# Moving the last gate chunk of the input projection into the normalisation stage, with the weight-chunk numbering of the projection stage shifted by one

A Trainium2 kernel in raw Bass, reviewed for correctness before it was run.

## The reference

~~~python
import jax, jax.numpy as jnp
from jax import lax
import numpy as np
D_MODEL = 1024
BATCH = 1
SEQ = 1024
DEPTH = 1
N_HEADS = 8
HEAD_DIM = 64
ATTN_WIDTH = N_HEADS * HEAD_DIM
DILATED_PATTERNS = ((128, 1), (512, 4), (2048, 16))
ATTN_BLOCK = 128
POOL_WINDOWS = (2, 4, 8, 16)
N_POOL_GROUPS = len(POOL_WINDOWS)
POOL_GROUP_DIM = 128
POOL_WIDTH = N_POOL_GROUPS * POOL_GROUP_DIM
N_BRANCHES = 2
IN_PROJ_WIDTH = 3 * ATTN_WIDTH + POOL_WIDTH + N_BRANCHES * D_MODEL
N_EXPERT_GROUPS = 4
EXPERTS_PER_GROUP = 8
N_EXPERTS = N_EXPERT_GROUPS * EXPERTS_PER_GROUP
TOP_K = 2
EXPERT_HIDDEN = 512
MOE_BLOCK = 128
RMS_EPS = 1e-6
NEG_INF = -1e30
kernel_name = "hybrid_dilated_attn_pool_hmoe"
def _rmsnorm(x, g):
    xf = x.astype(jnp.float32)
    y = xf * lax.rsqrt(jnp.mean(xf * xf, axis=-1, keepdims=True) + RMS_EPS)
    return (y * g.astype(jnp.float32)).astype(x.dtype)
def _dilated_branch(q, k, v, window, dilation):
    b_, h_, s_, e_ = q.shape
    steps = window // dilation
    span = dilation * ATTN_BLOCK
    s_pad = -(-s_ // span) * span
    n_strided = s_pad // dilation
    n_blk = n_strided // ATTN_BLOCK
    def to_blocks(t):
        t = jnp.pad(t, ((0, 0), (0, 0), (0, s_pad - s_), (0, 0)))
        t = t.reshape(b_, h_, n_strided, dilation, e_).transpose(0, 1, 3, 2, 4)
        return t.reshape(b_, h_, dilation, n_blk, ATTN_BLOCK, e_)
    def with_prev(t):
        prev = jnp.pad(t, ((0, 0), (0, 0), (0, 0), (1, 0), (0, 0), (0, 0)))[:, :, :, :-1]
        return jnp.concatenate([prev, t], axis=4)
    qb = to_blocks(q)
    kk = with_prev(to_blocks(k))
    vv = with_prev(to_blocks(v))
    s = jnp.einsum('bhcnqe,bhcnke->bhcnqk', qb, kk) * (HEAD_DIM ** -0.5)
    qi = jnp.arange(ATTN_BLOCK)[:, None]
    kj = jnp.arange(2 * ATTN_BLOCK)[None, :]
    dist = ATTN_BLOCK + qi - kj
    blk = jnp.arange(n_blk)[:, None, None]
    valid = (dist >= 0) & (dist <= steps) & (blk * ATTN_BLOCK - ATTN_BLOCK + kj >= 0)
    s = jnp.where(valid, s, NEG_INF)
    lse = jax.nn.logsumexp(s, axis=-1)
    p = jnp.exp(s - lse[..., None])
    o = jnp.einsum('bhcnqk,bhcnke->bhcnqe', p, vv)
    o = o.reshape(b_, h_, dilation, n_strided, e_).transpose(0, 1, 3, 2, 4).reshape(b_, h_, s_pad, e_)
    lse = lse.reshape(b_, h_, dilation, n_strided).transpose(0, 1, 3, 2).reshape(b_, h_, s_pad)
    return o[:, :, :s_], lse[:, :, :s_]
def _dilated_attention(q, k, v):
    outs, lses = [], []
    for window, dilation in DILATED_PATTERNS:
        o, l = _dilated_branch(q, k, v, window, dilation)
        outs.append(o)
        lses.append(l)
    wts = jax.nn.softmax(jnp.stack(lses, axis=0), axis=0)
    return jnp.einsum('gbhs,gbhse->bhse', wts, jnp.stack(outs, axis=0))
def _pool_mixer(u, w_mix, scale):
    b_, s_, _ = u.shape
    ug = u.reshape(b_, s_, N_POOL_GROUPS, POOL_GROUP_DIM).astype(jnp.float32)
    cs = jnp.cumsum(ug, axis=1)
    pos = jnp.arange(s_)
    outs = []
    for gi, w in enumerate(POOL_WINDOWS):
        c = cs[:, :, gi]
        lower = jnp.pad(c, ((0, 0), (w, 0), (0, 0)))[:, :s_]
        cnt = jnp.minimum(pos + 1, w).astype(jnp.float32)[None, :, None]
        outs.append((c - lower) / cnt - ug[:, :, gi])
    pooled = jnp.stack(outs, axis=2)
    mixed = jnp.einsum('bsgc,gcd->bsgd', pooled, w_mix.astype(jnp.float32))
    return (mixed.reshape(b_, s_, POOL_WIDTH) * scale.astype(jnp.float32)).astype(u.dtype)
def _hier_moe(h, w_rg, b_rg, w_re, b_re, w_gate, w_up, w_down):
    b_, s_, d_ = h.shape
    n_tok = b_ * s_
    hf = h.reshape(n_tok, d_)
    g_logits = jnp.dot(hf, w_rg).astype(jnp.float32) + b_rg.astype(jnp.float32)
    g_prob = jax.nn.softmax(g_logits, axis=-1)
    g_sel = jnp.argmax(g_logits, axis=-1).astype(jnp.int32)
    g_gate = jnp.take_along_axis(g_prob, g_sel[:, None], axis=1)[:, 0]
    e_logits_all = jnp.einsum('nd,gde->nge', hf, w_re).astype(jnp.float32) + b_re.astype(jnp.float32)
    e_logits = jnp.take_along_axis(e_logits_all, g_sel[:, None, None], axis=1)[:, 0]
    e_prob = jax.nn.softmax(e_logits, axis=-1)
    top_p, top_i = lax.top_k(e_prob, TOP_K)
    top_p = top_p / jnp.sum(top_p, axis=-1, keepdims=True)
    gate = g_gate[:, None] * top_p
    expert_id = g_sel[:, None] * EXPERTS_PER_GROUP + top_i.astype(jnp.int32)
    n_assign = n_tok * TOP_K
    e_flat = expert_id.reshape(n_assign)
    tok_flat = jnp.repeat(jnp.arange(n_tok, dtype=jnp.int32), TOP_K)
    w_flat = gate.reshape(n_assign)
    order = jnp.argsort(e_flat)
    e_s, tok_s, w_s = e_flat[order], tok_flat[order], w_flat[order]
    counts = jnp.bincount(e_flat, length=N_EXPERTS).astype(jnp.int32)
    start = jnp.cumsum(counts) - counts
    padded = (counts + MOE_BLOCK - 1) // MOE_BLOCK * MOE_BLOCK
    pend = jnp.cumsum(padded)
    pstart = pend - padded
    dest = pstart[e_s] + (jnp.arange(n_assign, dtype=jnp.int32) - start[e_s])
    buf_len = n_assign + N_EXPERTS * MOE_BLOCK
    n_blocks = buf_len // MOE_BLOCK
    buf_tok = jnp.full((buf_len,), n_tok, jnp.int32).at[dest].set(tok_s)
    buf_w = jnp.zeros((buf_len,), jnp.float32).at[dest].set(w_s)
    block_start = jnp.arange(n_blocks, dtype=jnp.int32) * MOE_BLOCK
    block_expert = jnp.minimum(jnp.searchsorted(pend, block_start, side='right'), N_EXPERTS - 1).astype(jnp.int32)
    x_rows = jnp.concatenate([hf, jnp.zeros((1, d_), hf.dtype)], axis=0)[buf_tok]
    x_rows = x_rows.reshape(n_blocks, MOE_BLOCK, d_)
    def expert_block(args):
        xb, e = args
        a = xb @ w_gate[e]
        bb = xb @ w_up[e]
        return (jax.nn.silu(a) * bb) @ w_down[e]
    y_rows = lax.map(expert_block, (x_rows, block_expert)).reshape(buf_len, d_)
    y = jnp.zeros((n_tok + 1, d_), jnp.float32).at[buf_tok].add(y_rows.astype(jnp.float32) * buf_w[:, None])
    return y[:n_tok].reshape(b_, s_, d_).astype(h.dtype)
def setup_inputs(seed: int = 0) -> dict:
    key = jax.random.key(seed)
    ks = jax.random.split(key, 18)
    f32 = jnp.float32
    nrm = lambda k, shape, scale: (jax.random.normal(k, shape, f32) * scale)
    return {
        "x": jax.random.normal(ks[0], (BATCH, SEQ, D_MODEL), f32),
        "norm1_g": 1.0 + nrm(ks[1], (DEPTH, D_MODEL), 0.02),
        "w_in": nrm(ks[2], (DEPTH, D_MODEL, IN_PROJ_WIDTH), D_MODEL ** -0.5),
        "q_norm_g": 1.0 + nrm(ks[3], (DEPTH, HEAD_DIM), 0.02),
        "k_norm_g": 1.0 + nrm(ks[4], (DEPTH, HEAD_DIM), 0.02),
        "w_attn_out": nrm(ks[5], (DEPTH, ATTN_WIDTH, D_MODEL), ATTN_WIDTH ** -0.5),
        "w_pool_mix": nrm(ks[6], (DEPTH, N_POOL_GROUPS, POOL_GROUP_DIM, POOL_GROUP_DIM), POOL_GROUP_DIM ** -0.5),
        "pool_scale": 1.0 + nrm(ks[7], (DEPTH, POOL_WIDTH), 0.1),
        "w_pool_out": nrm(ks[8], (DEPTH, POOL_WIDTH, D_MODEL), POOL_WIDTH ** -0.5),
        "w_o": nrm(ks[9], (DEPTH, D_MODEL, D_MODEL), D_MODEL ** -0.5),
        "norm2_g": 1.0 + nrm(ks[10], (DEPTH, D_MODEL), 0.02),
        "w_router_group": nrm(ks[11], (DEPTH, D_MODEL, N_EXPERT_GROUPS), D_MODEL ** -0.5),
        "b_router_group": nrm(ks[12], (DEPTH, N_EXPERT_GROUPS), 0.01),
        "w_router_expert": nrm(ks[13], (DEPTH, N_EXPERT_GROUPS, D_MODEL, EXPERTS_PER_GROUP), D_MODEL ** -0.5),
        "b_router_expert": nrm(ks[14], (DEPTH, N_EXPERT_GROUPS, EXPERTS_PER_GROUP), 0.01),
        "w_exp_gate": nrm(ks[15], (DEPTH, N_EXPERTS, D_MODEL, EXPERT_HIDDEN), D_MODEL ** -0.5),
        "w_exp_up": nrm(ks[16], (DEPTH, N_EXPERTS, D_MODEL, EXPERT_HIDDEN), D_MODEL ** -0.5),
        "w_exp_down": nrm(ks[17], (DEPTH, N_EXPERTS, EXPERT_HIDDEN, D_MODEL), EXPERT_HIDDEN ** -0.5),
    }
def reference(x, norm1_g, w_in, q_norm_g, k_norm_g, w_attn_out, w_pool_mix, pool_scale, w_pool_out,
              w_o, norm2_g, w_router_group, b_router_group, w_router_expert, b_router_expert,
              w_exp_gate, w_exp_up, w_exp_down):
    b_, s_, d_ = x.shape
    splits = [ATTN_WIDTH, 2 * ATTN_WIDTH, 3 * ATTN_WIDTH, 3 * ATTN_WIDTH + POOL_WIDTH,
              3 * ATTN_WIDTH + POOL_WIDTH + D_MODEL]
    for layer in range(DEPTH):
        h = _rmsnorm(x, norm1_g[layer])
        proj = h @ w_in[layer]
        q, k, v, u, gate_a, gate_p = jnp.split(proj, splits, axis=-1)
        q = _rmsnorm(q.reshape(b_, s_, N_HEADS, HEAD_DIM), q_norm_g[layer])
        k = _rmsnorm(k.reshape(b_, s_, N_HEADS, HEAD_DIM), k_norm_g[layer])
        v = v.reshape(b_, s_, N_HEADS, HEAD_DIM)
        q, k, v = (t.transpose(0, 2, 1, 3).astype(jnp.float32) for t in (q, k, v))
        attn = _dilated_attention(q, k, v).transpose(0, 2, 1, 3).reshape(b_, s_, ATTN_WIDTH).astype(x.dtype)
        y_a = attn @ w_attn_out[layer]
        y_p = _pool_mixer(u, w_pool_mix[layer], pool_scale[layer]) @ w_pool_out[layer]
        merged = jax.nn.sigmoid(gate_a) * y_a + jax.nn.sigmoid(gate_p) * y_p
        x = x + merged @ w_o[layer]
        h2 = _rmsnorm(x, norm2_g[layer])
        x = x + _hier_moe(h2, w_router_group[layer], b_router_group[layer], w_router_expert[layer],
                          b_router_expert[layer], w_exp_gate[layer], w_exp_up[layer], w_exp_down[layer])
    return x
_drawn_inputs = setup_inputs
def setup_inputs(seed=0):
    import zlib
    import numpy as np
    out = dict(_drawn_inputs(seed))
    spreads = {}
    factors = {'q_norm_g': 8.0, 'k_norm_g': 8.0, 'b_router_group': 7.117, 'b_router_expert': 3.977}
    for name, (base, spread) in spreads.items():
        noise = np.random.default_rng([zlib.crc32(name.encode()), seed]).standard_normal(out[name].shape)
        drawn = base * np.exp(spread * noise) if base else spread * noise
        out[name] = __import__('jax').numpy.asarray(drawn.astype(out[name].dtype))
    for name, factor in factors.items():
        out[name] = (out[name] * factor).astype(out[name].dtype)
    return out
~~~

## The kernel before

This version passed the check below.

Parts that the change does not touch are left out, as marked.

~~~python
from contextlib import ExitStack
import numpy as np
import concourse.bass as bass
from concourse import mybir
P = 128
ALU = mybir.AluOpType
ACT = mybir.ActivationFunctionType
AX_X = mybir.AxisListType.X
F32 = mybir.dt.float32
F32R = mybir.dt.float32r
I32 = mybir.dt.int32
U32 = mybir.dt.uint32
D = 1024
S = 1024
KC = D // P
TT = S // P
HD = 64
NH = 8
AW = NH * HD
PG = 4
WIN = (2, 4, 8, 16)
NW = 512
DILATED = ((128, 1), (512, 4), (2048, 16))
NG, NE = 4, 8
E = NG * NE
FH = 512
FC = FH // P
NR = NG + E
EPS = 1e-6
MASKED = -1e30
MOST = 16
NB = E + MOST
PAD = max(WIN)
C_ID, C_TRI, C_ONE = 0, P, 2 * P
C_CNT = 3 * P
C_D4 = C_CNT + PG * PAD
C_D8 = C_D4 + NG
C_EID = C_D8 + NE
C_TH = C_EID + E
C_TOK = C_TH + MOST
C_LOG = C_TOK + TT
C_IOTA = C_LOG + S
C_ALL = C_IOTA + P
# ... lines 44 to 66 left out
class Chain:
    def __init__(self, eng, sem, base=0):
        self.eng, self.sem, self.n = eng, sem, base
    def __call__(self, ins):
        self.n = self.n + 1
        ins.then_inc(self.sem, 1)
        self.eng.wait_ge(self.sem, self.n)
def three_passes(nc, out, a_hi, a_lo, b_hi, b_lo, first, last):
    nc.tensor.matmul(out, a_hi, b_hi, start=first, stop=False)
    nc.tensor.matmul(out, a_lo, b_hi, start=False, stop=False)
    return nc.tensor.matmul(out, a_hi, b_lo, start=False, stop=last)
class Scope:
    def __init__(self, nc, ctx, stage):
        self.nc, self.ctx, self.stage = nc, ctx, stage
    def sb(self, name, shape, dt=F32):
        return self.ctx.enter_context(self.nc.sbuf_tensor(f"{self.stage}_{name}", shape, dt))
    def ps(self, name, shape, dt=F32):
        return self.ctx.enter_context(self.nc.psum_tensor(f"{self.stage}_{name}_ps", shape, dt))
    def sem(self, name):
        return self.ctx.enter_context(self.nc.semaphore(f"{self.stage}_{name}"))
    def sems(self, name, n):
        return [self.sem(f"{name}{i}") for i in range(n)]
class SplitWeights:
    def __init__(self, nc, ctx, w_in):
        m = Scope(nc, ctx, "w_in")
        self.nc = nc
        self.QT, self.SL = 4, KC // 4
        self.raw = m.sb("raw", [P, 2, self.SL, NW])
        self.hi = m.sb("hi", [P, 2, KC, NW], F32R)
        self.lo = m.sb("lo", [P, 2, KC, NW], F32R)
        self.loaded = m.sems("loaded", 2)
        self.hi_done, self.lo_done = m.sem("hi_done"), m.sem("lo_done")
        self.rows = w_in[0].rearrange("(k p) n -> p k n", p=P)
    def load(self, sp, c, q, col):
        wait(sp, self.lo_done, c * self.QT + q - 1)
        sp.dma_start(self.raw[:, q % 2], self.rows[:, q * self.SL:(q + 1) * self.SL, bass.ds(col, NW)]
                     ).then_inc(self.loaded[q % 2], 16)
    def upper(self, act, c, q):
        act.wait_ge(self.loaded[q % 2], c * 32 + 16 * (q // 2 + 1))
        self.nc.scalar.copy(self.hi[:, c % 2, q * self.SL:(q + 1) * self.SL, :], self.raw[:, q % 2]
                            ).then_inc(self.hi_done, 1)
    def lower(self, eng, c, q):
        eng.wait_ge(self.hi_done, c * self.QT + q + 1)
        eng.tensor_tensor(self.lo[:, c % 2, q * self.SL:(q + 1) * self.SL, :], self.raw[:, q % 2],
                          self.hi[:, c % 2, q * self.SL:(q + 1) * self.SL, :].bitcast(F32),
                          ALU.subtract).then_inc(self.lo_done, 1)
def norm_and_transpose(nc, x, norm1_g, consts, w, h_hi, h_lo):
    with ExitStack() as ctx:
        m = Scope(nc, ctx, "norm")
        xs = m.sb("x", [P, TT, D])
        g = m.sb("g", [P, D])
        ident = m.sb("ident", [P, P])
        squares = m.sb("squares", [P, D])
        ssq = m.sb("ssq", [P, TT])
        var = m.sb("var", [P, TT])
        dev = m.sb("dev", [P, TT])
        rstd = m.sb("rstd", [P, TT])
        h = m.sb("h", [P, 2, D])
        turned = [m.ps(f"turned{b}", [P, KC, P]) for b in range(2)]
        x_loaded = m.sems("x_loaded", TT)
        g_loaded, id_loaded = m.sem("g_loaded"), m.sem("id_loaded")
        summed, var_done, dev_done = m.sem("summed"), m.sem("var_done"), m.sem("dev_done")
        rstd_done, scaled = m.sem("rstd_done"), m.sem("scaled")
        transposed, hi_done, lo_done = m.sem("transposed"), m.sem("hi_done"), m.sem("lo_done")
        half = TT // 2
        block = ctx.enter_context(nc.Block())
        @block.sync
        def _(sp):
            for t in range(TT):
                sp.dma_start(xs[:, t, :], x[0, t * P:(t + 1) * P, :]).then_inc(x_loaded[t], 16)
                if t == 0:
                    sp.dma_start(ident[:], consts[:, C_ID:C_ID + P]).then_inc(id_loaded, 16)
                    sp.dma_start(g[:], norm1_g[0:1, :].to_broadcast([P, D])).then_inc(g_loaded, 16)
            for q in range(w.QT):
                w.load(sp, 0, q, 3 * AW)
        @block.gpsimd
        def _(pool):
            for q in range(w.QT):
                w.lower(pool, 0, q)
        @block.scalar
        def _(act):
            def sums(b):
                for t in range(b * half, (b + 1) * half):
                    act.wait_ge(x_loaded[t], 16)
                    wait(act, summed, t)
                    nc.scalar.activation(squares[:], xs[:, t, :], ACT.Square,
                                         accum_out=ssq[:, t:t + 1]).then_inc(summed, 1)
            def root(b):
                act.wait_ge(var_done, b + 1)
                nc.scalar.activation(dev[:, b * half:(b + 1) * half], var[:, b * half:(b + 1) * half],
                                     ACT.Sqrt).then_inc(dev_done, 1)
            def upper(t):
                act.wait_ge(transposed, t + 1)
                nc.scalar.copy(h_hi[:, :, t * P:(t + 1) * P], turned[t % 2][:]).then_inc(hi_done, 1)
            sums(0)
            root(0)
            sums(1)
            root(1)
            for t in range(TT):
                upper(t)
                if t % 2:
                    w.upper(act, 0, t // 2)
        @block.vector
        def _(dve):
            def scale(b):
                r = slice(b * half, (b + 1) * half)
                dve.wait_ge(summed, (b + 1) * half)
                nc.vector.tensor_scalar(var[:, r], ssq[:, r], 1.0 / D, EPS, ALU.mult, ALU.add).then_inc(var_done, 1)
                dve.wait_ge(dev_done, b + 1)
                nc.vector.reciprocal(rstd[:, r], dev[:, r]).then_inc(rstd_done, 1)
                dve.wait_ge(rstd_done, b + 1)
            def apply(t):
                wait(dve, transposed, t - 1)
                nc.vector.scalar_tensor_tensor(out=h[:, t % 2, :], in0=xs[:, t, :], scalar=rstd[:, t:t + 1],
                                               in1=g[:], op0=ALU.mult, op1=ALU.mult).then_inc(scaled, 1)
            def lower(t):
                dve.wait_ge(hi_done, t + 1)
                nc.vector.tensor_tensor(h_lo[:, :, t * P:(t + 1) * P], turned[t % 2][:],
                                        h_hi[:, :, t * P:(t + 1) * P].bitcast(F32),
                                        ALU.subtract).then_inc(lo_done, 1)
            scale(0)
            dve.wait_ge(g_loaded, 16)
            for t in range(TT):
                apply(t)
                if t == 1:
                    scale(1)
                if t >= 1:
                    lower(t - 1)
            lower(TT - 1)
        @block.tensor
        def _(pe):
            pe.wait_ge(id_loaded, 16)
            for t in range(TT):
                pe.wait_ge(scaled, t + 1)
                wait(pe, lo_done, t - 1)
                for k in range(KC):
                    last = nc.tensor.transpose(turned[t % 2][:, k, :], h[:, t % 2, k * P:(k + 1) * P], ident[:])
                last.then_inc(transposed, 1)
def project(nc, w, h_hi, h_lo, qkv, rqk, u_dram, gates_dram):
    with ExitStack() as ctx:
        m = Scope(nc, ctx, "proj")
        CH = 8
        QT, SL, w_hi, w_lo = w.QT, w.SL, w.hi, w.lo
        staged = m.sb("staged", [P, 2, NW])
        sq = m.sb("sq", [P, 4 * AW])
        ssq = m.sb("ssq", [P, 2 * TT * NH])
        var = m.sb("var", [P, 2 * TT * NH])
        dev = m.sb("dev", [P, 2 * TT * NH])
        acc = [m.ps(f"acc{b}", [P, NW]) for b in range(4)]
        projected, evacuated = m.sem("projected"), m.sem("evacuated")
        stored = m.sems("stored", 2)
        var_done, dev_done, chain = m.sem("var_done"), m.sem("dev_done"), m.sem("chain")
        block = ctx.enter_context(nc.Block())
        @block.sync
        def _(sp):
            def load(c, col):
                for q in range(QT):
                    w.load(sp, c, q, col)
            with sp.Fori(1, 4) as c:
                load(c, c * NW - NW)
            with sp.Fori(4, CH) as c:
                load(c, c * NW)
        @block.scalar
        def _(act):
            def upper(c, q):
                if not isinstance(c, int) or c >= 2:
                    act.wait_ge(projected, c * 8 - 8)
                w.upper(act, c, q)
            def to_dram(c, t, dst, func, n):
                act.wait_ge(projected, c * 8 + t + 1)
                wait(act, stored[t % 2], n * 16)
                nc.scalar.activation(staged[:, t % 2, :], acc[t % 4][:], func).then_inc(evacuated, 1)
                act.wait_ge(evacuated, c * 8 + t + 1)
                act.dma_start(dst, staged[:, t % 2, :]).then_inc(stored[t % 2], 16)
            def split_next(c, t):
                if t % 2:
                    upper(c + 1, t // 2)
            def gate_chunk(c, more):
                for t in range(TT):
                    to_dram(c, t, gates_dram[t * P:(t + 1) * P, bass.ds(c * NW - 4 * NW, NW)],
                            ACT.Sigmoid, c * 4 - 12 + t // 2)
                    if more:
                        split_next(c, t)
            for t in range(TT):
                g, half = divmod(t, 2)
                to_dram(0, t, u_dram[g, :, half * NW:(half + 1) * NW], ACT.Copy, t // 2)
                if t % 2:
                    upper(1, t // 2)
            with act.Fori(1, 4) as c:
                for t in range(TT):
                    act.wait_ge(projected, c * 8 + t + 1)
                    nc.scalar.copy(qkv[:, c - 1, t, :], acc[t % 4][:]).then_inc(evacuated, 1)
                    split_next(c, t)
            with act.Fori(4, CH - 1) as c:
                gate_chunk(c, True)
            act.wait_ge(var_done, 1)
            nc.scalar.activation(dev[:], var[:], ACT.Sqrt).then_inc(dev_done, 1)
            gate_chunk(CH - 1, False)
            for b in range(2):
                act.wait_ge(stored[b], 16 * (4 + 16))
        @block.vector
        def _(dve):
            link = Chain(dve, chain)
            with dve.Fori(1, 5) as c:
                for q in range(QT):
                    w.lower(dve, c, q)
            dve.wait_ge(evacuated, 8 * 3)
            for s in range(2):
                for b in range(2):
                    half = qkv[:, s, b * 4:(b + 1) * 4, :].rearrange("p t n -> p (t n)")
                    link(nc.vector.tensor_tensor(sq[:], half, half, ALU.mult))
                    at = (s * 2 + b) * 4 * NH
                    link(nc.vector.tensor_reduce(ssq[:, at:at + 4 * NH], sq[:].rearrange("p (a e) -> p a e", e=HD),
                                                 AX_X, ALU.add))
            nc.vector.tensor_scalar(var[:], ssq[:], 1.0 / HD, EPS, ALU.mult, ALU.add).then_inc(var_done, 1)
            with dve.Fori(5, CH) as c:
                for q in range(QT):
                    w.lower(dve, c, q)
            dve.wait_ge(dev_done, 1)
            link(nc.vector.reciprocal(rqk[:].rearrange("p a b c -> p (a b c)"), dev[:]))
        @block.tensor
        def _(pe):
            def columns_first():
                for t in range(8):
                    g, half = divmod(t, 2)
                    wait(pe, evacuated, t - 3)
                    for k in range(KC):
                        if t == 0 and k % SL == 0:
                            pe.wait_ge(w.lo_done, k // SL + 1)
                        cols, toks = slice(g * P, (g + 1) * P), slice(half * NW, (half + 1) * NW)
                        last = three_passes(nc, acc[t % 4][:], w_hi[:, 0, k, cols], w_lo[:, 0, k, cols],
                                            h_hi[:, k, toks], h_lo[:, k, toks], k == 0, k == KC - 1)
                    last.then_inc(projected, 1)
            def tokens_first(c):
                for t in range(TT):
                    pe.wait_ge(evacuated, c * 8 + t - 3)
                    toks = slice(t * P, (t + 1) * P)
                    for k in range(KC):
                        if t == 0 and k % SL == 0:
                            pe.wait_ge(w.lo_done, c * QT + k // SL + 1)
                        last = three_passes(nc, acc[t % 4][:], h_hi[:, k, toks], h_lo[:, k, toks],
                                            w_hi[:, c % 2, k, :], w_lo[:, c % 2, k, :], k == 0, k == KC - 1)
                    last.then_inc(projected, 1)
            columns_first()
            with pe.Fori(1, CH) as c:
                tokens_first(c)
def attend(nc, consts, quarters, q_norm_g, k_norm_g, u_dram, qkv, rqk, attn_hi, attn_lo, pooled):
    with ExitStack() as ctx:
        m = Scope(nc, ctx, "attn")
        PAIRS, IT = NH // 2, 2 * TT
        ORDER = (0, 6, 1, 5, 2, 4, 3, 7)
        TURNS = {IT: [(0, 0)], IT + 1: [(0, 1), (1, 0)], IT + 2: [(1, 1)]}
        ident = m.sb("ident", [P, P])
        log_held = m.sb("log_held", [P, S])
        ratio = m.sb("ratio", [P, PG, PAD])
        norm_g = m.sb("norm_g", [P, 2])
        scale_g = m.sb("scale_g", [P, 2])
        qk_st = m.sb("qk_st", [P, 2, TT, 2, 2, HD])
        v_st = m.sb("v_st", [P, TT, P])
        q_split = m.sb("q_split", [P, 2, S], F32R)
# ... lines 327 to 336 left out
        run = m.sb("run", [P, 2, PAD + S])
        score = [m.ps(f"score{b}", [P, S]) for b in range(2)]
        turned = m.ps("turned", [P, TT, P])
        out = [m.ps(f"out{b}", [P, 2, NW // 2]) for b in range(2)]
        c_loaded, g_loaded, u_loaded = m.sem("c_loaded"), m.sem("g_loaded"), m.sem("u_loaded")
        g_scaled, qk_staged, v_staged = m.sem("g_scaled"), m.sem("qk_staged"), m.sem("v_staged")
# ... lines 343 to 351 left out
        def _(sp):
            sp.dma_start(ident[:], consts[:, C_ID:C_ID + P]).then_inc(c_loaded, 16)
            sp.dma_start(log_held[:], consts[:, C_LOG:C_LOG + S]).then_inc(c_loaded, 16)
            sp.dma_start(ratio[:].rearrange("p g w -> p (g w)"), consts[:, C_CNT:C_CNT + PG * PAD]
                         ).then_inc(c_loaded, 16)
# ... lines 357 to 385 left out
        def _(dve):
# ... lines 387 to 397 left out
            def qk_lower(hp, a, s):
                low = slice(HD, P) if s == 0 else slice(0, P)
                hi, lo = (q_split, q_split) if s == 0 else (k_hi, k_lo)
                for half in range(2):
                    cols = slice(half * NW, (half + 1) * NW)
                    dve.wait_ge(qk_hi_done, hp * 8 + a * 4 + s * 2 + half + 1)
                    nc.vector.scalar_tensor_tensor(
                        out=lo[low, a, cols], in0=score[s][low, cols], scalar=scale_g[low, s:s + 1],
                        in1=hi[low, a, cols].bitcast(F32), op0=ALU.mult, op1=ALU.subtract).then_inc(qk_lo_done, 1)
            def mask_and_max(hp, i):
                b, n = i % 2, (ORDER[i // 2] + 1) * P
# ... lines 409 to 419 left out
            def normalise(hp, t):
# ... lines 421 to 423 left out
                nc.vector.tensor_tensor(
                    heads_out[:, t % 2, :].rearrange("p (a e) -> p a e", a=2),
                    out[t % 2][:, 0, 0:P].rearrange("p (a e) -> p a e", a=2),
                    rden[:, t % 2].unsqueeze(2).to_broadcast([P, 2, HD]), ALU.mult).then_inc(normed, 1)
            def lower(hp, t):
                dve.wait_ge(hi_done, hp * TT + t + 1)
                at = (slice(None), hp, slice(ORDER[t] * P, (ORDER[t] + 1) * P))
                nc.vector.tensor_tensor(attn_lo[at], out[t % 2][:, 1, 0:P], attn_hi[at].bitcast(F32),
                                        ALU.subtract).then_inc(lo_done, 1)
            def average(g):
                dve.wait_ge(windows_done, g + 1)
# ... lines 435 to 468 left out
        def _(act):
# ... lines 470 to 481 left out
            def copy_prob(hp, i):
# ... lines 483 to 485 left out
                nc.scalar.copy(prob_t[:, b, 0:j, :], turned[:, 0:j, :]).then_inc(p_copied, 1)
            def upper(hp, t):
                act.wait_ge(out_turned, hp * TT + t + 1)
                nc.scalar.copy(attn_hi[:, hp, ORDER[t] * P:(ORDER[t] + 1) * P], out[t % 2][:, 1, 0:P]
# ... lines 490 to 511 left out
        def _(pe):
            def turn_qk(hp, a, s):
                pe.wait_ge(qk_staged, hp * 4 + s * 2 + 2)
                if not a:
                    wait(pe, maxed, hp * IT - 1 + s if not isinstance(hp, int) or hp else 0)
                for t in range(TT):
                    half = t // (TT // 2)
# ... lines 519 to 543 left out
            def weigh(hp, i):
# ... lines 545 to 547 left out
                if a == 0:
                    wait(pe, lo_done, hp * TT + max(t - 1, 0))
                if i == 0:
                    pe.wait_ge(v_staged, hp + 1)
# ... lines 552 to 580 left out
class Quarters:
    SL = 2
    def __init__(self, nc, ctx, w_attn_out, w_pool_out, w_o):
        m = Scope(nc, ctx, "quarters")
        self.nc = nc
        self.raw = ctx.enter_context(nc.sbuf_tensor("quarters_raw", [P, 2, self.SL, NW], F32, side="right"))
# ... lines 587 to 591 left out
        self.sources += [o[c, q] for c in range(2) for q in range(4)]
    def load(self, sp, n):
        wait(sp, self.lo_done, n - 1)
        sp.dma_start(self.raw[:, n % 2], self.sources[n]).then_inc(self.loaded[n % 2], 16)
    def upper(self, act, n, w_hi):
        act.wait_ge(self.loaded[n % 2], 16 * (n // 2 + 1))
        self.nc.scalar.copy(w_hi, self.raw[:, n % 2]).then_inc(self.hi_done, 1)
    def lower(self, dve, n, w_hi, w_lo):
        dve.wait_ge(self.hi_done, n + 1)
        self.nc.vector.tensor_tensor(w_lo, self.raw[:, n % 2], w_hi.bitcast(F32), ALU.subtract
                                     ).then_inc(self.lo_done, 1)
def merge(nc, consts, quarters, gates_dram, w_pool_mix, pool_scale, attn_hi, attn_lo, pooled,
          pool_hi, pool_lo, mt_hi, mt_lo):
    with ExitStack() as ctx:
        m = Scope(nc, ctx, "merge")
        QT, SL, BK = 4, 2, AW // P
# ... lines 608 to 625 left out
        def _(sp):
            sp.dma_start(mix[:], w_pool_mix[0].rearrange("g c d -> c g d")).then_inc(mix_loaded, 16)
            def gates(n):
                c, t = divmod(n, TT)
                wait(sp, added, n - 1)
# ... lines 631 to 634 left out
            for g in range(PG):
                sp.dma_start(pscale[:, g:g + 1], pool_scale[0, g * P:(g + 1) * P].unsqueeze(1)).then_inc(mix_loaded, 16)
            sp.dma_start(ident[:], consts[:, C_ID:C_ID + P]).then_inc(id_loaded, 16)
            for q in (2, 3):
                quarters.load(sp, q)
# ... lines 640 to 650 left out
        def _(act):
# ... lines 652 to 655 left out
            def mix_upper(n):
                g, half = divmod(n, 2)
                act.wait_ge(mixed, n + 1)
                nc.scalar.activation(pool_hi[:, g, half * NW:(half + 1) * NW], mixed_ps[n % 4][:], ACT.Copy,
                                     scale=pscale[:, g:g + 1]).then_inc(mix_hi, 1)
            def upper(n):
                c, t = divmod(n, TT)
                act.wait_ge(transposed, n + 1)
# ... lines 664 to 677 left out
        def _(dve):
# ... lines 679 to 687 left out
            def combine(n):
                b = n % 2
                dve.wait_ge(gate_loaded[b], 32 * (n // 2 + 1))
                dve.wait_ge(attn_done, n + 1)
                nc.vector.tensor_tensor(part[:, 0, :], acc[b][0][:], gate[:, b, 0, :], ALU.mult).then_inc(gated, 1)
                dve.wait_ge(pool_done, n + 1)
                nc.vector.tensor_tensor(part[:, 1, :], acc[b][1][:], gate[:, b, 1, :], ALU.mult).then_inc(gated, 1)
                dve.wait_ge(gated, 2 * n + 2)
                wait(dve, transposed, n - 1)
                nc.vector.tensor_tensor(merged[:, b, :], part[:, 0, :], part[:, 1, :], ALU.add).then_inc(added, 1)
                dve.wait_ge(added, n + 1)
            def lower(n):
                c, t = divmod(n, TT)
                dve.wait_ge(hi_done, n + 1)
                at = (slice(None), slice(c * BK, (c + 1) * BK), slice(t * P, (t + 1) * P))
                nc.vector.tensor_tensor(mt_lo[at], turned[n % 2][:], mt_hi[at].bitcast(F32),
                                        ALU.subtract).then_inc(lo_done, 1)
            for c in range(2):
                for q in range(QT):
# ... lines 707 to 717 left out
        def _(pe):
            def branch(n, s, hi, lo, done):
                c, t = divmod(n, TT)
                toks = slice(t * P, (t + 1) * P)
                for k in range(BK):
                    q = (s * BK + k) // SL
                    if t == 0 and k % SL == 0:
                        pe.wait_ge(quarters.lo_done, c * QT + q + 1)
                    last = three_passes(nc, acc[n % 2][s][:], hi[:, k, toks], lo[:, k, toks],
                                        w_hi[:, s * BK + k, :], w_lo[:, s * BK + k, :], k == 0, k == BK - 1)
                last.then_inc(done, 1)
                return last
            def turn(n):
                pe.wait_ge(added, n + 1)
                wait(pe, lo_done, n - 1)
                for j in range(BK):
                    last = nc.tensor.transpose(turned[n % 2][:, j, :], merged[:, n % 2, j * P:(j + 1) * P], ident[:])
# ... lines 735 to 753 left out
def output_and_norm(nc, consts, quarters, x, norm2_g, w_rg, w_re, mt_hi, mt_lo, logits_t, x1_dram, h2_dram):
    with ExitStack() as ctx:
        m = Scope(nc, ctx, "out")
        QT, SL = 4, KC // 4
# ... lines 758 to 774 left out
        FIRST = 2 * QT
# ... lines 776 to 781 left out
        def _(sp):
# ... lines 783 to 789 left out
            for n in range(2 * TT):
# ... lines 791 to 794 left out
                if n == 0:
                    sp.dma_start(ident[:], consts[:, C_ID:C_ID + P]).then_inc(c_loaded, 16)
                    sp.dma_start(g[:], norm2_g[0:1, :].to_broadcast([P, D])).then_inc(c_loaded, 16)
                    sp.dma_start(router[:, :, 0:NG], w_rg[0].rearrange("(p c) e -> p c e", c=KC)).then_inc(r_loaded, 16)
# ... lines 799 to 839 left out
        def _(dve):
# ... lines 841 to 843 left out
            def add(n):
                c, t = divmod(n, TT)
                dve.wait_ge(x_loaded[n % 2], 16 * (n // 2 + 1))
                dve.wait_ge(projected, n + 1)
                nc.vector.tensor_tensor(x1[:, t, c * NW:(c + 1) * NW], acc[n % 4][:], xin[:, n % 2, :],
                                        ALU.add).then_inc(added, 1)
# ... lines 850 to 873 left out
        def _(pe):
            def products(n):
                c, t = divmod(n, TT)
                toks = slice(t * P, (t + 1) * P)
                wait(pe, added, n - 3)
                for k in range(KC):
                    if t == 0 and k % SL == 0:
                        pe.wait_ge(quarters.lo_done, FIRST + c * QT + k // SL + 1)
                    last = three_passes(nc, acc[n % 4][:], mt_hi[:, k, toks], mt_lo[:, k, toks],
                                        w_hi[:, c, k, :], w_lo[:, c, k, :], k == 0, k == KC - 1)
                last.then_inc(projected, 1)
            def turn(t):
                pe.wait_ge(normed, t + 1)
# ... lines 887 to 908 left out
class ExpertBlocks:
    HALF = D * FH // P // 2
# ... lines 911 to 940 left out
    def counts_of_blocks(self):
        return [*self.w_hi_done, *self.w_lo_done, *self.used, self.row_ready, self.y_row_ready, self.x_turned, self.x_hi_done,
                self.x_lo_done, self.act_done, self.hid_done, self.h_turned, self.h_hi_done, self.h_lo_done,
                self.y_copied]
    def load(self, sp, i, expert, mats):
        for h in [2 * w + j for w in mats for j in range(2)]:
            src = self.w[h // 2][0, expert].rearrange("(p c) n -> p (c n)", p=P)
# ... lines 948 to 952 left out
    def gather(self, pool, i, b, column):
        wait(pool, self.x_turned, i + 1 - self.slots if not isinstance(i, int) or i >= self.slots else 0)
        self.nc.gpsimd.tensor_copy(self.row_of[b][:], self.row_idx[:, bass.ds(column, 1)]).then_inc(self.row_ready, 1)
        rows_due = held_value(pool, i + 1)
# ... lines 957 to 961 left out
    def store_y(self, pool, i, b, n, column):
        if n is not None:
            wait(pool, self.stored[b], n * 16)
        self.nc.gpsimd.tensor_copy(self.y_row_of[b][:], self.y_idx[:, bass.ds(column, 1)]).then_inc(self.y_row_ready, 1)
        rows_due, copies_due = held_value(pool, i + 1), held_value(pool, i + 1)
# ... lines 967 to 969 left out
        pool.indirect_dma_start(out=self.y_dram,
                                out_offset=bass.IndirectOffsetOnAxis(ap=self.y_row_of[b][:, 0:1], axis=0),
                                in_=self.y[:, b, :], in_offset=None, bounds_check=2 * S - 1, oob_is_err=False
                                ).then_inc(self.stored[b], 16)
    def turn_x(self, pe, i, b, n):
        pe.wait_ge(self.gathered[b], n * 16 + 16)
# ... lines 976 to 979 left out
    def x_upper(self, act, i, b):
        act.wait_ge(self.x_turned, i + 1)
        wait(act, self.used[3], i + 1 - self.slots if not isinstance(i, int) or i >= self.slots else 0)
        self.nc.scalar.copy(self.xt_hi[:, b], self.xt_ps[:]).then_inc(self.x_hi_done, 1)
    def x_lower(self, dve, i, b):
# ... lines 985 to 987 left out
    def w_upper(self, act, i, h):
        act.wait_ge(self.loaded[h], (i - self.first) * 16 + 16)
        wait(act, self.used[h], i)
        self.nc.scalar.copy(self.w_hi[:, h, :], self.raw[:, h, :]).then_inc(self.w_hi_done[h], 1)
    def w_lower(self, eng, i, h):
        eng.wait_ge(self.w_hi_done[h], i + 1)
# ... lines 994 to 1047 left out
    def copy_y(self, act, i, b, n):
        act.wait_ge(self.used[5], i + 1)
        if n is not None:
            wait(act, self.stored[b], n * 16)
        self.nc.scalar.copy(self.y[:, b, :], self.y_ps[:].rearrange("p c n -> p (c n)")).then_inc(self.y_copied, 1)
def x1_into_raw(sp, x, blocks_done, x1_dram, raw, loaded):
# ... lines 1054 to 1058 left out
def psum_of_experts(m):
    return (m.ps("xt", [P, KC, P]), m.ps("gate", [P, FH]), m.ps("up", [P, FH]), m.ps("ht", [P, FC, P]),
            m.ps("y", [P, D // NW, NW]))
def route_and_experts(nc, soft, consts, b_rg, b_re, w_gate, w_up, w_down, logits_t, row_idx, y_idx, gates, over,
                      raw, h2_dram, x1_dram, y_dram):
    with ExitStack() as ctx:
# ... lines 1065 to 1112 left out
        def _(sp):
            sp.dma_start(ident[:], consts[:, C_ID:C_ID + P]).then_inc(c_loaded, 16)
            sp.dma_start(tri[:], consts[:, C_TRI:C_TRI + P]).then_inc(c_loaded, 16)
            sp.dma_start(ones[:], consts[:, C_ONE:C_ONE + P]).then_inc(c_loaded, 16)
            sp.dma_start(small[:], consts[:, C_D4:C_LOG]).then_inc(c_loaded, 16)
            sp.dma_start(iota[:], consts[:, C_IOTA:C_ALL]).then_inc(c_loaded, 16)
            sp.dma_start(bias[:, 0:NG], b_rg[0:1, :].to_broadcast([P, NG])).then_inc(b_loaded, 16)
            sp.dma_start(bias[:, NG:NR], b_re.rearrange("a g e -> a (g e)").to_broadcast([P, E])).then_inc(b_loaded, 16)
# ... lines 1121 to 1131 left out
        def _(pool):
# ... lines 1133 to 1151 left out
            for b in range(2):
                pool.wait_ge(x.stored[b], 16 * E // 2)
        @block.scalar
        def _(act):
# ... lines 1156 to 1320 left out
        def _(pe):
# ... lines 1322 to 1358 left out
            x.down(pe, E - 1)
def blocks_beyond(nc, soft, consts, w_gate, w_up, w_down, row_idx, y_idx, over, raw, h2_dram, x1_dram, y_dram):
    with ExitStack() as ctx:
        m = Scope(nc, ctx, "beyond")
# ... lines 1363 to 1381 left out
        def _(sp):
            sp.dma_start(ident[:], consts[:, C_ID:C_ID + P]).then_inc(id_loaded, 16)
            def body(i):
                expert = sp.value_load(over[0:1, bass.ds(i, 1)], min_val=0, max_val=E - 1)
# ... lines 1386 to 1388 left out
        def _(pool):
            x.clear_rows(pool)
            def body(i):
                x.gather(pool, i, 0, i + E - 1)
                x.store_y(pool, i, 0, None, i + E - 1)
                pool.wait_ge(x.stored[0], i * 16)
            each(pool, body)
        @block.scalar
# ... lines 1397 to 1429 left out
def clear_released_semaphores(nc):
# ... lines 1431 to 1433 left out
    with nc.Block() as block:
        @block.gpsimd
        def _(pool):
            for a, b in zip(first, last):
                pool.sem_clear(range(a, b + 1))
def combine(nc, gates, raw, y_dram, out):
    with ExitStack() as ctx:
        m = Scope(nc, ctx, "sum")
        x1 = raw[:, 0:4, :].rearrange("p h (t d) -> p (h t) d", d=D)
        y = m.sb("y", [P, TT, 2, D])
        y_loaded = m.sems("y_loaded", TT)
        first, added, stored = m.sem("first"), m.sem("added"), m.sem("stored")
        block = ctx.enter_context(nc.Block())
        @block.sync
# ... lines 1448 to 1452 left out
        def _(dve):
            for t in range(TT):
                dve.wait_ge(y_loaded[t], 16)
                for k, done in ((0, first), (1, added)):
                    nc.vector.scalar_tensor_tensor(out=x1[:, t, :], in0=y[:, t, k, :], scalar=gates[:, k, t:t + 1],
                                                   in1=x1[:, t, :], op0=ALU.mult, op1=ALU.add).then_inc(done, 1)
                    if k == 0:
                        dve.wait_ge(first, t + 1)
        @block.scalar
        def _(act):
            for t in range(TT):
                act.wait_ge(added, t + 1)
                act.dma_start(out[0, t * P:(t + 1) * P, :], x1[:, t, :]).then_inc(stored, 16)
            act.wait_ge(stored, 16 * TT)
def decoder_layer(nc, x, norm1_g, w_in, q_norm_g, k_norm_g, w_attn_out, w_pool_mix, pool_scale, w_pool_out, w_o,
                  norm2_g, w_rg, b_rg, w_re, b_re, w_gate, w_up, w_down, consts, out):
    def dram(name, shape, dt=F32):
        return nc.dram_tensor(name, shape, dt).ap()
    u_dram = dram("u_scratch", [PG, P, S])
    gates_dram = dram("gates_scratch", [S, 2 * D])
    x1_dram = dram("x1_scratch", [S, D])
    h2_dram = dram("h2_scratch", [S, D])
    y_dram = dram("y_scratch", [2 * S, D])
    def held(ctx, side, *tensors):
        return [ctx.enter_context(nc.sbuf_tensor(n, s, d, side=side)) for n, s, d in tensors]
    heads, merged, branches, qkv_held, quarters_held = (ExitStack() for _ in range(5))
    with ExitStack() as small:
        soft = Scope(nc, small, "soft")
        h_hi, h_lo = held(heads, "left", ("h_hi", [P, KC, S], F32R), ("h_lo", [P, KC, S], F32R))
        w = SplitWeights(nc, heads, w_in)
        norm_and_transpose(nc, x, norm1_g, consts, w, h_hi, h_lo)
        quarters = Quarters(nc, quarters_held, w_attn_out, w_pool_out, w_o)
        qkv, rqk = held(qkv_held, "right", ("qkv", [P, 3, TT, AW], F32), ("rqk", [P, 2, TT, NH], F32))
        project(nc, w, h_hi, h_lo, qkv, rqk, u_dram, gates_dram)
        heads.close()
        attn_hi, attn_lo, pooled = held(branches, "left", ("attn_hi", [P, AW // P, S], F32R),
                                        ("attn_lo", [P, AW // P, S], F32R), ("pooled", [P, PG, S], F32))
        attend(nc, consts, quarters, q_norm_g, k_norm_g, u_dram, qkv, rqk, attn_hi, attn_lo, pooled)
        qkv_held.close()
        pool_hi, pool_lo = held(branches, "left", *((n, [P, PG, S], F32R) for n in ("pool_hi", "pool_lo")))
        mt_hi, mt_lo = held(merged, "right", ("mt_hi", [P, KC, S], F32R), ("mt_lo", [P, KC, S], F32R))
        merge(nc, consts, quarters, gates_dram, w_pool_mix, pool_scale, attn_hi, attn_lo, pooled,
              pool_hi, pool_lo, mt_hi, mt_lo)
        branches.close()
        logits_t, row_idx, y_idx, gates, over = held(
            small, "left", ("logits_t", [P, S], F32), ("row_idx", [P, NB], U32), ("y_idx", [P, NB], U32),
            ("gates", [P, 2, TT], F32), ("over", [P, 1 + MOST], I32))
        output_and_norm(nc, consts, quarters, x, norm2_g, w_rg, w_re, mt_hi, mt_lo, logits_t, x1_dram, h2_dram)
        merged.close()
        quarters_held.close()
        (raw,) = held(small, "left", ("raw", [P, 6, ExpertBlocks.HALF], F32))
        route_and_experts(nc, soft, consts, b_rg, b_re, w_gate, w_up, w_down, logits_t, row_idx, y_idx, gates,
                          over, raw, h2_dram, x1_dram, y_dram)
        clear_released_semaphores(nc)
        blocks_beyond(nc, soft, consts, w_gate, w_up, w_down, row_idx, y_idx, over, raw, h2_dram, x1_dram, y_dram)
        combine(nc, gates, raw, y_dram, out)
_INS = ["x", "norm1_g", "w_in", "q_norm_g", "k_norm_g", "w_attn_out", "w_pool_mix", "pool_scale", "w_pool_out", "w_o",
        "norm2_g", "w_router_group", "b_router_group", "w_router_expert", "b_router_expert", "w_exp_gate",
        "w_exp_up", "w_exp_down"]
_OUTS = [((1, S, D), "float32")]
def kernel(**inputs):
# ... lines 1514 to 1519 left out
    for name, a in [(n, _np.ascontiguousarray(inputs[n])) for n in _INS] + [("shape_constants", shape_constants())]:
        arrays[f"in_{name}_dram"] = a
        args.append(nc.dram_tensor(f"in_{name}_dram", a.shape, _mybir.dt.from_np(a.dtype), kind="ExternalInput").ap())
    for i, (shape, dtype) in enumerate(_OUTS):
        dt = _mybir.dt.from_np(_np.dtype(dtype))
        args.append(nc.dram_tensor(f"out_{i}_dram", shape, dt, kind="ExternalOutput").ap())
# ... lines 1526 to 1529 left out
~~~

## The change

The TensorEngine only transposes during the normalisation stage, so the change gives it the products of one 512-column gate chunk there, each token tile being multiplied as soon as its transposed halves are split. That chunk takes weight chunk 0. The pool chunk's weights are loaded and split as chunk 1 in the same stage, and the projection stage handles its remaining seven chunks from weight chunk 1 on. The gate results go through a sigmoid and a two-slot staging buffer into the last 512 columns of `gates_dram`.

~~~diff
--- before.py
+++ after.py
@@ -109,9 +109,9 @@
         eng.wait_ge(self.hi_done, c * self.QT + q + 1)
         eng.tensor_tensor(self.lo[:, c % 2, q * self.SL:(q + 1) * self.SL, :], self.raw[:, q % 2],
                           self.hi[:, c % 2, q * self.SL:(q + 1) * self.SL, :].bitcast(F32),
                           ALU.subtract).then_inc(self.lo_done, 1)
-def norm_and_transpose(nc, x, norm1_g, consts, w, h_hi, h_lo):
+def norm_and_first_chunk(nc, x, norm1_g, consts, w, h_hi, h_lo, gates_dram):
     with ExitStack() as ctx:
         m = Scope(nc, ctx, "norm")
         xs = m.sb("x", [P, TT, D])
         g = m.sb("g", [P, D])
@@ -122,8 +122,11 @@
         dev = m.sb("dev", [P, TT])
         rstd = m.sb("rstd", [P, TT])
         h = m.sb("h", [P, 2, D])
         turned = [m.ps(f"turned{b}", [P, KC, P]) for b in range(2)]
+        acc = [m.ps(f"acc{b}", [P, NW]) for b in range(4)]
+        staged = m.sb("staged", [P, 2, NW])
+        projected, evacuated, stored = m.sem("projected"), m.sem("evacuated"), m.sems("stored", 2)
         x_loaded = m.sems("x_loaded", TT)
         g_loaded, id_loaded = m.sem("g_loaded"), m.sem("id_loaded")
         summed, var_done, dev_done = m.sem("summed"), m.sem("var_done"), m.sem("dev_done")
         rstd_done, scaled = m.sem("rstd_done"), m.sem("scaled")
@@ -136,14 +139,20 @@
                 sp.dma_start(xs[:, t, :], x[0, t * P:(t + 1) * P, :]).then_inc(x_loaded[t], 16)
                 if t == 0:
                     sp.dma_start(ident[:], consts[:, C_ID:C_ID + P]).then_inc(id_loaded, 16)
                     sp.dma_start(g[:], norm1_g[0:1, :].to_broadcast([P, D])).then_inc(g_loaded, 16)
+                if t == half:
+                    for q in range(2):
+                        w.load(sp, 0, q, 4 * AW + 3 * NW)
+            for q in range(2, w.QT):
+                w.load(sp, 0, q, 4 * AW + 3 * NW)
             for q in range(w.QT):
-                w.load(sp, 0, q, 3 * AW)
+                w.load(sp, 1, q, 3 * AW)
         @block.gpsimd
         def _(pool):
-            for q in range(w.QT):
-                w.lower(pool, 0, q)
+            for c in range(2):
+                for q in range(w.QT):
+                    w.lower(pool, c, q)
         @block.scalar
         def _(act):
             def sums(b):
                 for t in range(b * half, (b + 1) * half):
@@ -161,12 +170,25 @@
             sums(0)
             root(0)
             sums(1)
             root(1)
+            def gates(t):
+                act.wait_ge(projected, t + 1)
+                wait(act, stored[t % 2], 16 * (t // 2))
+                nc.scalar.activation(staged[:, t % 2, :], acc[t % 4][:], ACT.Sigmoid).then_inc(evacuated, 1)
+                act.wait_ge(evacuated, t + 1)
+                act.dma_start(gates_dram[t * P:(t + 1) * P, 3 * NW:4 * NW], staged[:, t % 2, :]
+                              ).then_inc(stored[t % 2], 16)
             for t in range(TT):
                 upper(t)
-                if t % 2:
-                    w.upper(act, 0, t // 2)
+                for c, q in [(0, 2 * t), (0, 2 * t + 1)] if t < 2 else [(1, t - 2)] if t < 6 else []:
+                    w.upper(act, c, q)
+                if t >= 2:
+                    gates(t - 2)
+            gates(TT - 2)
+            gates(TT - 1)
+            for b in range(2):
+                act.wait_ge(stored[b], 16 * TT // 2)
         @block.vector
         def _(dve):
             def scale(b):
                 r = slice(b * half, (b + 1) * half)
@@ -194,19 +216,32 @@
                     lower(t - 1)
             lower(TT - 1)
         @block.tensor
         def _(pe):
+            def products(t):
+                pe.wait_ge(lo_done, t + 1)
+                wait(pe, evacuated, t - 3)
+                toks = slice(t * P, (t + 1) * P)
+                for k in range(KC):
+                    if t == 0 and k % w.SL == 0:
+                        pe.wait_ge(w.lo_done, k // w.SL + 1)
+                    last = three_passes(nc, acc[t % 4][:], h_hi[:, k, toks], h_lo[:, k, toks],
+                                        w.hi[:, 0, k, :], w.lo[:, 0, k, :], k == 0, k == KC - 1)
+                last.then_inc(projected, 1)
             pe.wait_ge(id_loaded, 16)
             for t in range(TT):
                 pe.wait_ge(scaled, t + 1)
                 wait(pe, lo_done, t - 1)
                 for k in range(KC):
                     last = nc.tensor.transpose(turned[t % 2][:, k, :], h[:, t % 2, k * P:(k + 1) * P], ident[:])
                 last.then_inc(transposed, 1)
+                if t >= 1:
+                    products(t - 1)
+            products(TT - 1)
 def project(nc, w, h_hi, h_lo, qkv, rqk, u_dram, gates_dram):
     with ExitStack() as ctx:
         m = Scope(nc, ctx, "proj")
-        CH = 8
+        CH = 7
         QT, SL, w_hi, w_lo = w.QT, w.SL, w.hi, w.lo
         staged = m.sb("staged", [P, 2, NW])
         sq = m.sb("sq", [P, 4 * AW])
         ssq = m.sb("ssq", [P, 2 * TT * NH])
@@ -220,9 +255,9 @@
         @block.sync
         def _(sp):
             def load(c, col):
                 for q in range(QT):
-                    w.load(sp, c, q, col)
+                    w.load(sp, c + 1, q, col)
             with sp.Fori(1, 4) as c:
                 load(c, c * NW - NW)
             with sp.Fori(4, CH) as c:
                 load(c, c * NW)
@@ -230,9 +265,9 @@
         def _(act):
             def upper(c, q):
                 if not isinstance(c, int) or c >= 2:
                     act.wait_ge(projected, c * 8 - 8)
-                w.upper(act, c, q)
+                w.upper(act, c + 1, q)
             def to_dram(c, t, dst, func, n):
                 act.wait_ge(projected, c * 8 + t + 1)
                 wait(act, stored[t % 2], n * 16)
                 nc.scalar.activation(staged[:, t % 2, :], acc[t % 4][:], func).then_inc(evacuated, 1)
@@ -262,15 +297,15 @@
             act.wait_ge(var_done, 1)
             nc.scalar.activation(dev[:], var[:], ACT.Sqrt).then_inc(dev_done, 1)
             gate_chunk(CH - 1, False)
             for b in range(2):
-                act.wait_ge(stored[b], 16 * (4 + 16))
+                act.wait_ge(stored[b], 16 * TT // 2 * (CH - 3))
         @block.vector
         def _(dve):
             link = Chain(dve, chain)
             with dve.Fori(1, 5) as c:
                 for q in range(QT):
-                    w.lower(dve, c, q)
+                    w.lower(dve, c + 1, q)
             dve.wait_ge(evacuated, 8 * 3)
             for s in range(2):
                 for b in range(2):
                     half = qkv[:, s, b * 4:(b + 1) * 4, :].rearrange("p t n -> p (t n)")
@@ -280,9 +315,9 @@
                                                  AX_X, ALU.add))
             nc.vector.tensor_scalar(var[:], ssq[:], 1.0 / HD, EPS, ALU.mult, ALU.add).then_inc(var_done, 1)
             with dve.Fori(5, CH) as c:
                 for q in range(QT):
-                    w.lower(dve, c, q)
+                    w.lower(dve, c + 1, q)
             dve.wait_ge(dev_done, 1)
             link(nc.vector.reciprocal(rqk[:].rearrange("p a b c -> p (a b c)"), dev[:]))
         @block.tensor
         def _(pe):
@@ -291,22 +326,22 @@
                     g, half = divmod(t, 2)
                     wait(pe, evacuated, t - 3)
                     for k in range(KC):
                         if t == 0 and k % SL == 0:
-                            pe.wait_ge(w.lo_done, k // SL + 1)
+                            pe.wait_ge(w.lo_done, QT + k // SL + 1)
                         cols, toks = slice(g * P, (g + 1) * P), slice(half * NW, (half + 1) * NW)
-                        last = three_passes(nc, acc[t % 4][:], w_hi[:, 0, k, cols], w_lo[:, 0, k, cols],
+                        last = three_passes(nc, acc[t % 4][:], w_hi[:, 1, k, cols], w_lo[:, 1, k, cols],
                                             h_hi[:, k, toks], h_lo[:, k, toks], k == 0, k == KC - 1)
                     last.then_inc(projected, 1)
             def tokens_first(c):
                 for t in range(TT):
                     pe.wait_ge(evacuated, c * 8 + t - 3)
                     toks = slice(t * P, (t + 1) * P)
                     for k in range(KC):
                         if t == 0 and k % SL == 0:
-                            pe.wait_ge(w.lo_done, c * QT + k // SL + 1)
+                            pe.wait_ge(w.lo_done, c * QT + QT + k // SL + 1)
                         last = three_passes(nc, acc[t % 4][:], h_hi[:, k, toks], h_lo[:, k, toks],
-                                            w_hi[:, c % 2, k, :], w_lo[:, c % 2, k, :], k == 0, k == KC - 1)
+                                            w_hi[:, (c + 1) % 2, k, :], w_lo[:, (c + 1) % 2, k, :], k == 0, k == KC - 1)
                     last.then_inc(projected, 1)
             columns_first()
             with pe.Fori(1, CH) as c:
                 tokens_first(c)
@@ -1479,9 +1514,9 @@
     with ExitStack() as small:
         soft = Scope(nc, small, "soft")
         h_hi, h_lo = held(heads, "left", ("h_hi", [P, KC, S], F32R), ("h_lo", [P, KC, S], F32R))
         w = SplitWeights(nc, heads, w_in)
-        norm_and_transpose(nc, x, norm1_g, consts, w, h_hi, h_lo)
+        norm_and_first_chunk(nc, x, norm1_g, consts, w, h_hi, h_lo, gates_dram)
         quarters = Quarters(nc, quarters_held, w_attn_out, w_pool_out, w_o)
         qkv, rqk = held(qkv_held, "right", ("qkv", [P, 3, TT, AW], F32), ("rqk", [P, 2, TT, NH], F32))
         project(nc, w, h_hi, h_lo, qkv, rqk, u_dram, gates_dram)
         heads.close()
~~~

## The check

The check is the build for the chip, then a run in the instruction-level simulator with its race detector on. The run must end, and the outputs must be finite and agree with the reference within bounds. The ways it can end:

A. it passes
B. a data race: two accesses to the same memory (SBUF, PSUM or DRAM) that nothing orders, a PSUM bank conflict among them
C. a semaphore race: a wait that different increments can meet, or an increment or clear that is not ordered with a wait and can change what the wait sees
D. deadlock or hang: instructions wait on each other for ever, whether the build finds the cycle, the simulator stops, or the run times out
E. NaN or inf turns up in an output or on the way
F. wrong values: finite, but they differ from the reference by more than the check allows
G. a read of memory that was never written or still holds another tile's data, or an access out of bounds
H. the build refuses the kernel: no space, an operand or instruction that the hardware rules do not allow, or a check of the builder such as low-precision accumulation
I. the chip stops the program with an error

## The review, before the run

**Columns and destinations.** The moved chunk loads from `4 * AW + 3 * NW` = 3584, the last 512 of 4096 columns, and stores to `3 * NW:4 * NW`. With `CH = 7`, `project` loads q, k, v at 0, 512, 1024 and gates at 2048, 2560, 3072, stored at 0, 512, 1024. All four gate chunks are covered once. Pool columns use `3 * AW` as chunk 1.

**Raw weight buffer.** Load n = 4c+q waits `lo_done` ≥ n-1, so load n-2 was fully consumed. ACT issues `upper` as (0,0),(0,1) at t=0, (0,2),(0,3) at t=1, and (1,0) to (1,3) at t=2..5. That matches the order in which Pool lowers them. The `loaded` thresholds `c * 32 + 16 * (q // 2 + 1)` match two loads per buffer per chunk.

**Possible cycle in the norm block.** `products(0)` needs `w.lo_done` = 4, hence ACT's t=1 uppers, hence `transposed` ≥ 2. PE transposes tile 1 before `products(0)`, so this resolves. It also needs `lower(0)`, which follows `scale(1)` on DVE. That depends only on `sums(1)` and `root(1)`, which ACT runs before any `upper`. ACT's `gates(t-2)` at trip t needs `products(t-2)`, which PE runs before transposing tile t. `products(7)` needs `evacuated` ≥ 4, met by `gates(3)` at trip 5, and `lo_done` = 8, met through `upper(7)`, which precedes `gates(5)`. No cycle was found.

**h_hi, h_lo.** `pe.wait_ge(lo_done, t + 1)` covers DVE's write. It also covers ACT's, because `lower` first waits `hi_done`.

**acc and staged.** `wait(pe, evacuated, t - 3)` protects the four-deep `acc`. `stored[t % 2]` ≥ 16*(t//2) protects `staged`, and also keeps one DMA in flight per semaphore. The final wait of 64 equals four stores of 16.

**PSUM.** Two `turned` tensors take two banks each and four `acc` take one each, exactly eight. The Trainium skill page "PSUM — Partial Sum Buffer" gives eight 2 KiB banks per partition. Transposes never share a bank with an accumulation, and each group of 24 matmuls is contiguous.

**SBUF.** h pair 64 KiB, weights 72 KiB, norm scope about 52.7 KiB with the new 4 KiB `staged`: about 189 KiB. The page "SBUF — State Buffer" leaves roughly 208 KiB.

**Weight slots in `project`.** This is the most delicate arithmetic. Project chunk c uses weight chunk c+1 and slot (c+1)%2. Chunk 0 reads slot 1, and its `lo_done` waits are 5 to 8. `upper(1)` overwrites slot 0 with no `projected` wait. Its last reader was the norm stage's PE, and ACT saw `projected` = 8 there in `gates(7)`. For c ≥ 2 the slot's previous reader is project chunk c-2, finished at `projected` = 8(c-1), exactly the `c * 8 - 8` waited. DVE's lower follows through `hi_done`.

**Loop totals.** SP loads weight chunks 2 to 7. ACT uppers 2, then 3 to 5, then 6 and 7. DVE lowers 2 to 5, then 6 and 7. PE consumes 1 to 7. These agree. `evacuated` ≥ 24 still means u, q and k are out. `c * 4 - 12` gives 4, 8, 12 earlier stores for the three gate chunks, and the last wait is 16*8//2*4 = 256 for 16 stores per slot.

**w.lo_done changing hands.** Pool makes increments 1 to 8. DVE's ninth comes after ACT's `upper(1, 0)`, which follows a PE product that waited for 8. The increments are ordered.

**Expressions.** `(c + 1) % 2` indices were already used by ACT's split of the next chunk, so the builder accepts them.

**Numerics.** Operands, the three passes and the sigmoid are unchanged.

**Least trust.** The norm scope takes four more semaphores, and `clear_released_semaphores` runs only after the expert stage. If the allocator's supply was nearly spent before that, a later stage could receive an uncleared one. The visible scopes suggest room, but the omitted ones cannot be counted exactly.

Chances: A 90%, B 2%, C 2%, D 2%, E 0.5%, F 1%, G 0.5%, H 1.5%, I 0.5%.

Forecast: A

## The result

The version passed the check.

## An earlier try

An earlier version of this change deadlocked:

~~~text
DeadlockException: Deadlock detected!
simulate(): machine quiescent with 49 timeline(s) still parked — deadlock:
  core 0 I-132: parked on SemWait { wait: SyncWait { sync_type: semaphore, id: 123, ant_name: Some("norm_transposed"), wait_mode: sem_ge_imm, wait_value: Some(3), wait_reg: None }, receive_overhead_ns: 8 }
  core 0 I-134: parked on DeviceAcquire { device: Engine { engine: Activation, component: WAIT_STAGE }, role: OTHER, parts: DeviceParts { mask: 65535, mode: 0 } }
  core 0 I-136: parked on DeviceAcquire { device: Engine { engine: Activation, component: WAIT_STAGE }, role: OTHER, parts: DeviceParts { mask: 65535, mode: 0 } }
  core 0 I-138: parked on DeviceAcquire { device: Engine { engine: Activation, component: WAIT_STAGE }, role: OTHER, parts: DeviceParts { mask: 65535, mode: 0 } }
  core 0 I-219: parked on SemWait { wait: SyncWait { sync_type: semaphore, id: 124, ant_name: Some("norm_hi_done"), wait_mode: sem_ge_imm, wait_value: Some(3), wait_reg: None }, receive_overhead_ns: 7 }
  core 0 I-221: parked on DeviceAcquire { device: Engine { engine: DVE, component: WAIT_STAGE }, role: OTHER, parts: DeviceParts { mask: 65535, mode: 0 } }
[cut]
~~~

From that version to this one:

~~~diff
--- before.py
+++ after.py
@@ -174,19 +174,20 @@
             def gates(t):
                 act.wait_ge(projected, t + 1)
                 wait(act, stored[t % 2], 16 * (t // 2))
                 nc.scalar.activation(staged[:, t % 2, :], acc[t % 4][:], ACT.Sigmoid).then_inc(evacuated, 1)
                 act.wait_ge(evacuated, t + 1)
                 act.dma_start(gates_dram[t * P:(t + 1) * P, 3 * NW:4 * NW], staged[:, t % 2, :]
                               ).then_inc(stored[t % 2], 16)
             for t in range(TT):
                 upper(t)
-                w.upper(act, t // w.QT, t % w.QT)
+                for c, q in [(0, 2 * t), (0, 2 * t + 1)] if t < 2 else [(1, t - 2)] if t < 6 else []:
+                    w.upper(act, c, q)
                 if t >= 2:
                     gates(t - 2)
             gates(TT - 2)
             gates(TT - 1)
             for b in range(2):
                 act.wait_ge(stored[b], 16 * TT // 2)
         @block.vector
         def _(dve):
             def scale(b):
~~~

## Why

**The split order on ACT.** The earlier try decides this place, since the two versions differ nowhere else.

- On PE, code order is: transposes of tile 1, then `products(0)`, then transposes of tile 2. `products(0)` waits `w.lo_done` up to 4 through `pe.wait_ge(w.lo_done, k // w.SL + 1)`, with `w.SL` equal to 2.
- On ACT in the earlier try, `w.upper(act, t // w.QT, t % w.QT)` split one piece per trip. Trips 0 and 1 split pieces 0 and 1. Trip 2 began with `upper(2)`, which waits `transposed` ≥ 3, and piece 2 stood behind it.
- So PE, at k = 4, waited for a third lowered piece. Pool could lower it only after ACT's split, which stood after `upper(2)`. ACT waited there for the transposes of tile 2, which PE issues only after `products(0)`.

The log shows `norm_transposed` with value 3 and `norm_hi_done` with value 3. The second is DVE's `lower(2)`, a victim of the stopped `upper(2)`. The entry for PE is not among the printed lines, so that leg comes from the code.

The present line issues `[(0, 2 * t), (0, 2 * t + 1)] if t < 2`. All four pieces are split before `upper(2)`, and to reach the last one ACT needs no more from PE than `transposed` ≥ 2. PE has issued both transposes before `products(0)`.

**Loads among the x tiles.** SP puts two weight loads at `t == half`. Their thresholds `c * self.QT + q - 1` are -1 and 0, so they wait for nothing. With `range(3)` there, SP would wait for `lo_done` ≥ 1 before issuing the x tiles after tile 4. Pool's first lowering needs an ACT split, and ACT's splits stand after `sums(1)`, which waits for those tiles. That would be a cycle too (not run).

**Weight slots across the two stages.** The stage `project` now reads slot `(c + 1) % 2`. Its `upper(1, ...)` skips the `projected` wait and writes slot 0, which the norm stage's products read. ACT has already passed `act.wait_ge(projected, t + 1)` with t = 7 in `gates(TT - 1)`, so those products are finished. For project chunk c ≥ 2, `act.wait_ge(projected, c * 8 - 8)` covers chunk c-2, the slot's last reader. Leaving `c % 2` in `tokens_first` would multiply another chunk's weights or race with their replacement (not run).

**Continuing counts.** `w.lo_done` and `w.hi_done` carry on from 8. Project chunk 0 waits 5 to 8, and chunk c waits `c * QT + QT + k // SL + 1`. Without the added `QT` in `tokens_first`, PE could pass before the chunk's lower parts were written (not run). SP loads weight chunks 2 to 7, ACT and DVE process the same six, and PE consumes 1 to 7.

**New buffers.** `wait(pe, evacuated, t - 3)` matches four `acc` tensors. `wait(act, stored[t % 2], 16 * (t // 2))` matches two `staged` slots and keeps one store in flight per semaphore. Two `turned` tensors of two banks and four `acc` of one bank fill the eight PSUM banks exactly. A fifth `acc` would find no bank (not run).

**Not settled.** The pass does not show which of these waits are needed rather than implied by others. It gives neither the time gained nor the number of free semaphores.

## On a chip

The pass leaves open how the chip paces the norm stage, where GpSimd subtracts two SBUF operands while VectorE also works there. By the Trainium skill page "SBUF — State Buffer", a VectorE instruction with two SBUF inputs and a GpSimd instruction that reads SBUF take turns on a shared port, which the page describes as one blocking until the other finishes. No chip run is shown.

## The review in hindsight

The forecast was right. The deciding step was "PE transposes tile 1 before `products(0)`, so this resolves." It counted `transposed` ≥ 2 against the last split of chunk 0, and that is the place where the earlier try stopped, with the third piece behind `upper(2)`. The shift of slots and counts by one was also worked through with numbers that hold.

There is a real gap. The paragraph on cycles follows PE, ACT and DVE but never SP's queue, where two weight loads now stand between x tiles. They are safe because `range(2)` keeps both thresholds at or below zero, as the diff and the unchanged `load` show. The least trust went to the supply of semaphores, while the margin that the earlier try had broken was the order of the splits on ACT.

## What to carry to other kernels

When a consumer moves into an earlier stage, list for its first trip every piece it needs. Check that each engine issues those pieces before its own first wait on something the consumer's engine does afterwards. Spreading a producer evenly, one piece per trip, closes a cycle as soon as the first consumer needs more pieces than the trips before that wait supply. Where a stage keeps a running count or a slot parity from the stage before, recompute every threshold and the last reader of each slot.
